# A change to a kernel

A Trainium2 kernel in Tile. Each change is traced through the code before it is run; then its result is given, and at the end why.

## The inputs

From the reference program:

~~~python
D_MODEL = 1024
BATCH = 1
SEQ = 1024
DEPTH = 1
DEC_BATCH = 1
DEC_SEQ = 1024
PAST_LEN = 128
N_MEM = 256
DA_HEADS = 4
DA_DH = D_MODEL // 16
DA_DV = 2 * DA_DH
DA_W = DA_HEADS * DA_DV
CV_W = D_MODEL // 4
CONV_K = 3
MX_HEADS = 4
MX_DH = D_MODEL // 16
MX_W = MX_HEADS * MX_DH
MIX_W = DA_W + CV_W + MX_W
QK_W = 2 * DA_HEADS * DA_DH
SPLITS = (QK_W, QK_W, DA_W, DA_W, CV_W, CV_W, CV_W, CV_W, MX_W, MX_W)
IN_W = sum(SPLITS)
ROPE_THETA = 500000.0
ROT_DIM = DA_DH // 4
Q_BLOCK = 128
ALPHA = (2 * DEPTH) ** 0.25
BETA = (8 * DEPTH) ** -0.25
LN_EPS = 1e-5
kernel_name = "hybrid_diffattn_shortconv_memxattn_encoder"
_first_inputs = setup_inputs
_narrow_inputs = setup_inputs
~~~

The reference program's inputs, by name, type and shape:

~~~text
x_prompt: float32 [1, 1024, 1024]
x_sample: float32 [1, 1024, 1024]
mem_prompt: float32 [1, 256, 1024]
mem_sample: float32 [1, 256, 1024]
in_ln_g: float32 [1024]
in_ln_b: float32 [1024]
w_in: float32 [1, 1024, 3584]
w_mem_kv: float32 [1, 1024, 512]
lam_q1: float32 [1, 64]
lam_k1: float32 [1, 64]
lam_q2: float32 [1, 64]
lam_k2: float32 [1, 64]
subln_g: float32 [1, 128]
conv_w: float32 [1, 3, 256]
w_o: float32 [1, 1024, 1024]
ln_g: float32 [1, 1024]
ln_b: float32 [1, 1024]
~~~

## The kernel

This version passes the check below. Parts that the changes do not touch are left out, as marked.

~~~python
import heapq
import math
from contextlib import ExitStack
import numpy as np
import concourse.bass as bass
import concourse.tile as tile
from concourse import mybir
from concourse.masks import make_identity
from concourse._compat import with_exitstack
F32 = mybir.dt.float32
F32R = mybir.dt.float32r
AF = mybir.ActivationFunctionType
ALU = mybir.AluOpType
AX = mybir.AxisListType
PSUM = bass.MemoryType.PSUM
DRAM = bass.MemoryType.DRAM
P = 128
D = 1024
S = 1024
HS = 512
KB = D // P
H = 4
DH = 64
NMEM = 256
ROT = 16
THETA = 500000.0
ALPHA = 2.0 ** 0.25
EPS = 1e-5
# ... lines 29 to 31 left out
CB, CC, CH, CG = 2048, 2304, 2560, 2816
QM, GM = 3072, 3328
MKV = 3584
X1, X2, X3 = 3000, 4200, 6200
PD = 1000
TX = (8600, 10600, 14400, 16400, 20500, 22500, 26500, 28500)
TN, TM = 2300, 4500
N0, N1 = 19700, 34000
P2 = 2000
WS = 2500, 5000
W0, W1 = 2500, 1500
LAG = 2200
FD = 800
# ... lines 45 to 50 stand in the diff
WD = 2600
SETS = (("Q", 4), ("K", 4), ("V", 4), ("G", 4), ("CB", 2), ("CC", 2), ("CH", 2), ("CG", 2),
        ("QM", 2), ("GM", 2), ("MK", 2), ("MV", 2))
TILE = {}
for _n, _c in SETS:
    for _j in range(_c):
        TILE[_n, _j] = len(TILE)
NT = len(TILE)
SWAP = list(range(8, 16)) + list(range(8)) + list(range(16, 32))
MEMORDER = (0, 2, 1, 3)
def rope_tables():
    inv = (np.float32(THETA) ** (-np.arange(0, ROT, 2, dtype=np.float32) / np.float32(ROT))).astype(np.float32)
    ang = np.arange(S, dtype=np.float32)[:, None] * inv[None, :]
    cos, sin = np.cos(ang).astype(np.float32).T, np.sin(ang).astype(np.float32).T
    out = np.zeros((P, 2, S), np.float32)
# ... lines 66 to 70 left out
class Flow:
    def __init__(self):
        self.t, self.n, self.due = 0.0, 0, []
    def pe(self, ns):
        self.t += ns
        while self.due and self.due[0][0] <= self.t:
            heapq.heappop(self.due)[2]()
    def after(self, ns, fn):
        done = []
        def once():
            if not done:
                done.append(True)
                fn()
        self.n += 1
        heapq.heappush(self.due, (self.t + ns, self.n, once))
        return once
# ... lines 87 to 91 left out
def encoder(ctx, tc, x0, x1, xt1, memt, wt, wo, cols, lam4, rope, ln_rows, y0, y1):
    nc = tc.nc
    X, Y = (x0, x1), (y0, y1)
    fl = Flow()
    after = fl.after
    ctx.enter_context(tc.manual_schedule())
    pool = ctx.enter_context(tc.tile_pool(name="sb", bufs=1))
    dram = ctx.enter_context(tc.tile_pool(name="dr", bufs=1, space=DRAM))
    psS = ctx.enter_context(tc.tile_pool(name="psS", bufs=2, space=PSUM))
# ... lines 101 to 103 left out
    BUFS = dict(wraw=2, wh=2, wl=2, kh=2, kl=2, qh=3, ql=3, vh=2, vl=2, e0=8, ev=5, gt=2, og=2, r0=4, small=16)
    def sb(shape, dt, tag, name):
        return pool.tile(shape, dt, tag=tag, name=name, bufs=BUFS.get(tag, 1))
    def bank(shape, name):
        return psX.tile(shape, F32, tag="x", name=name)
    dma = nc.sync.dma_start
    V, G, A, T = nc.vector, nc.gpsimd, nc.scalar, nc.tensor
    def hi_of(out, x, scale=1.0):
        G.tensor_scalar(out, x, scale, 1.0, op0=ALU.mult, op1=ALU.mult)
    def lo_of(out, x, hi, eng=None):
        (eng or V).tensor_tensor(out, x, hi.bitcast(F32), op=ALU.subtract)
    def flat(t, offset, ap):
        return bass.AP(tensor=t.tensor, offset=t.offset + offset, ap=ap)
    const = {}
    def constants():
        ident = const["ident"] = pool.tile([P, P], F32, name="ident")
        make_identity(nc, ident)
        ones = const["ones"] = pool.tile([P, 1], F32, name="ones")
        G.memset(ones, 1.0)
        mhalf = const["mhalf"] = pool.tile([P, 8], F32, name="mhalf")
        G.memset(mhalf, -0.5)
        ccol = const["ccol"] = pool.tile([P, 32], F32, name="ccol")
# ... lines 126 to 132 stand in the diff
        V.tensor_scalar(gain, ccol[:, 22:23], 0.5 * (1.0 - LAM_INIT), None, op0=ALU.mult)
        cwh = const["cwh"] = pool.tile([P, 2, 3], F32, name="cwh")
        V.tensor_scalar(cwh, ccol[:, 16:22].rearrange("p (j k) -> p j k", j=2), 0.5, None, op0=ALU.mult)
        lpr = sb([P, 2, DH], F32, "sq", "lpr")
        V.tensor_tensor(lpr[:, 0], lamt[:, 0], lamt[:, 1], op=ALU.mult)
        V.tensor_tensor(lpr[:, 1], lamt[:, 2], lamt[:, 3], op=ALU.mult)
        ls = pool.tile([P, 2], F32, name="ls")
        V.reduce_sum(ls, lpr, axis=AX.X)
        le = pool.tile([P, 2], F32, name="le")
        lam = pool.tile([P, 1], F32, name="lam")
        lamneg = const["lamneg"] = pool.tile([P, 1], F32, name="lamneg")
        def close():
            V.tensor_scalar(lam, le[:, 0:1], le[:, 1:2], LAM_INIT, op0=ALU.subtract, op1=ALU.add)
            V.tensor_scalar(lamneg, lam, -1.0, None, op0=ALU.mult)
        after(3000, lambda: A.activation(le, ls, AF.Exp))
        after(6000, close)
    def dt_(shape, name):
        return dram.tile(shape, F32, name=name)
    g_d = [dt_([H, P, S], f"gate{g}") for g in range(2)]
    gm_d = [dt_([2, P, S], f"gm{g}") for g in range(2)]
    km_d = dt_([2, P, 2 * NMEM], "km")
# ... lines 154 to 159 stand in the diff
    def new_hT(half):
        for k in range(KB):
            for n in "hl":
                hT[n, k, half] = sb([P, HS], F32R, f"{n}{k}_{half}", f"hT{n}{k}_{half}")
    def row_stats(g, t, xt):
        st = stats[g]
        bs = sb([P, 2, 6], F32, "small", "bs")
        for j in range(2):
            V.bn_stats(bs[:, j, :], xt[:, j * HS:(j + 1) * HS])
        mv = sb([P, 2], F32, "small", "mv")
        V.bn_aggr(mv, bs)
        nm = sb([P, 2], F32, "small", "nm")
        V.tensor_scalar(nm[:, 0:1], mv[:, 0:1], -1.0, None, op0=ALU.mult)
        V.tensor_scalar(nm[:, 1:2], mv[:, 1:2], EPS, None, op0=ALU.add)
        def finish():
            G.tensor_tensor(st[:, 1, t:t + 1], nm[:, 1:2], const["mhalf"][:, 0:1], op=ALU.pow)
            G.tensor_tensor(st[:, 0, t:t + 1], nm[:, 0:1], st[:, 1, t:t + 1], op=ALU.mult)
        after(PD, finish)
    xs = []
    def load_x(t):
        xs.append(sb([P, D], F32, ("kh", "kh", "kl", "kl", "cy", "th", "vh", "vl")[t], "x"))
        dma(xs[t], X[0][t * P:(t + 1) * P, :])
    def norm_tile(t):
        st = stats[0]
        A.activation(xs[t], xs[t], AF.Identity, bias=st[:, 0, t:t + 1], scale=st[:, 1, t:t + 1])
    def norm_transpose(half, kb):
        gcol, bcol = const["ccol"][:, 0:8], const["ccol"][:, 8:16]
        pt = psS.tile([P, S], F32, tag="s", name="pt")[:, 0:HS]
        for i in range(4):
            T.transpose(pt[:, i * P:(i + 1) * P], xs[4 * half + i][:, kb * P:(kb + 1) * P], const["ident"])
        hf = sb([P, HS], F32, "ev", "hf")
        A.activation(hf, pt, AF.Identity, bias=bcol[:, kb:kb + 1], scale=gcol[:, kb:kb + 1])
        hi_of(hT["h", kb, half], hf)
        lo_of(hT["l", kb, half], hf, hT["h", kb, half])
        fl.pe(440)
    def keep_stats():
        def turn():
            pw = bank([16, P], "pst")
            T.transpose(pw, stats[1].rearrange("p i t -> p (i t)"), const["ident"])
            rw = sb([16, P], F32, "ev", "strw")
            A.activation(rw, pw, AF.Copy)
            fl.pe(110)
            after(800, lambda: dma(st_d.rearrange("i (t c) -> (i t) c", c=P), rw))
        extra.append((fl.t, turn))
    def stats_step(t):
        x = sb([P, D], F32, "cu" if t % 2 else "cy", "xs")
        dma(x, X[1][t * P:(t + 1) * P, :])
# ... lines 207 to 211 left out
    def park_rows(half, kb):
        gcol, bcol = const["ccol"][:, 0:8], const["ccol"][:, 8:16]
        c = slice(half * HS, half * HS + HS)
        if kb == 0:
            rowsh[half] = sb([P, 2, HS], F32, "vm", "strow")
            dma(rowsh[half], flat(st_d, half * HS, [[0, P], [S, 2], [1, HS]]))
        rows, tag = rowsh[half], ("kmh", "kml")[kb % 2]
        x = sb([P, HS], F32, "ev", "xt")
        dma(x, xt1[kb * P:(kb + 1) * P, c])
# ... lines 221 to 225 left out
        def close():
            G.tensor_tensor(x, x, shift, op=ALU.add)
            hi = sb([P, HS], F32R, tag, "hhi")
            hi_of(hi, x)
            def low():
                V.tensor_tensor(x, x, hi.bitcast(F32), op=ALU.subtract)
                after(2000, lambda: dma(h_d[half][kb, 0], hi.bitcast(F32)))
                after(2000, lambda: dma(h_d[half][kb, 1], x))
            after(X3 - X2, low)
        after(X1, begin)
        after(X2, close)
    rowsh = {}
    def fetch_rows(half, gap):
        new_hT(half)
        def step(kb):
            for i, n in enumerate("hl"):
                dma(hT[n, kb, half].bitcast(F32), h_d[half][kb, i])
        for kb in range(KB):
            after(kb * gap, lambda kb=kb: step(kb))
    raws, split, parked, sets = {}, {}, {}, [0]
    def weights_load(key, c=slice(0, D)):
        if key in split:
            return
        if key in parked:
            tags = ("wh", "wl")
            if fillers.deep():
                sets[0] += 1
                tags = ("wraw", "wraw") if sets[0] % 3 == 1 else tags
            split[key] = [sb([P, D], F32R, t, "wp") for t in tags]
            for t, src in zip(split[key], parked[key]):
                dma(t.bitcast(F32), src)
            return
        if key not in raws:
            raws[key] = sb([P, D], F32, "wraw", "wraw")
        elif c.start == 0:
            return
        dma(raws[key][:, c], wt[TILE[key]][:, c])
    def weights_split(key, eng=None, parts=1):
        if key not in split:
            weights_load(key)
        if key not in split:
            raw = raws.pop(key)
            wh = sb([P, D], F32R, "wh", "wh")
            wl = sb([P, D], F32R, "wl", "wl")
            halves = [slice(i * HS, (i + 1) * HS) for i in range(2)]
            if parts > 1:
                for i, c in enumerate(halves):
                    if key[1] and i == 0:
                        A.activation(wh[:, c], raw[:, c], AF.Copy)
                    else:
                        hi_of(wh[:, c], raw[:, c])
                    lo_of(wl[:, c], raw[:, c], wh[:, c], V if key[1] and i == 0 else G)
            elif fillers.i < n_first:
                A.activation(wh, raw, AF.Copy) if fillers.i < 4 else hi_of(wh, raw)
                for c, e in zip(halves, (V, G)):
                    lo_of(wl[:, c], raw[:, c], wh[:, c], e)
            else:
                hi_of(wh, raw)
                if eng is V:
                    after(1500, lambda: lo_of(wl, raw, wh, V))
                else:
                    lo_of(wl, raw, wh, G)
            split[key] = wh, wl
            if fillers.i >= n_first - 5:
                pd = dt_([2, P, D], f"w{TILE[key]}")
                def park():
                    for d, t in zip(pd, (wh, wl)):
                        dma(d, t.bitcast(F32))
                    parked[key] = pd
                after(WP1 if fillers.i < n_first else WP, park)
    class Fillers:
# ... lines 297 to 307 stand in the diff
                if key is not None and (not out or out[-1] != key):
                    out.append(key)
                if len(out) == 3:
                    break
            return out
        def step(self):
            while not self.done() and self.items[self.i][0] == "do":
                self.items[self.i][1]()
                self.i += 1
# ... lines 317 to 324 stand in the diff
                    self.k = 0
                return True
            key = (name, j)
            if self.k == 0:
                keys = self.ahead(self.i)
                for old in [o for o in split if o not in (keys if self.deep() else keys[:2])]:
                    del split[old]
                weights_split(key)
                self.keys = keys
                self.ps = self.next_bank(f"p{name}")
            wh, wl = split[key]
            kb, ps = self.k, self.ps
            k = slice(kb * P, (kb + 1) * P)
            if name in ("MK", "MV"):
                hh, hl = memh[kb][:, 0], memh[kb][:, 1]
            else:
                hh, hl = hT["h", kb, half], hT["l", kb, half]
            T.matmul(ps, wh[:, k], hh, start=kb == 0, stop=False)
            T.matmul(ps, wh[:, k], hl, start=False, stop=False)
            T.matmul(ps, wl[:, k], hh, start=False, stop=kb == KB - 1)
            self.k += 1
            if self.k == 1:
                if self.i == 3:
                    after(2600, lambda key=self.keys[1]: weights_split(key))
                elif len(self.keys) > 1:
                    weights_split(self.keys[1], None if self.tiles[self.i] == self.tiles[self.i - 1] or self.i < n_first else V)
                if len(self.keys) > 2 and (self.keys[2] not in parked or self.deep()):
                    load = lambda key=self.keys[2]: weights_load(key)
                    load() if self.i < n_first else after(WD, load)
            if self.k == KB:
# ... lines 355 to 357 left out
            fl.pe(650)
            return True
        def next_bank(self, name):
            self.bank ^= 1
            return psF.tile([P, HS], F32, tag=f"f{self.bank}", name=name)
        def left(self):
            return sum(KB for it in self.items[self.i:] if it[0] != "do") - self.k
    def store(dst, src, ns=1500):
        after(ns, lambda: dma(dst, src))
    QT, KT = {}, {}
    def rotated(ps, half, scale, outs):
        c, r = slice(half * HS, half * HS + HS), const["rope"]
        sw = sb([P, HS], F32, "ev", "sw")
        V.stream_shuffle(sw, ps, SWAP)
        t = sb([P, HS], F32, "ev", "rt")
        V.tensor_tensor(t, ps, r[:, 0, c], op=ALU.mult)
        hi, lo = outs
        def join():
            G.tensor_tensor(sw, sw, r[:, 1, c], op=ALU.mult)
            G.tensor_tensor(t, t, sw, op=ALU.add)
            after(RD, lambda: A.activation(hi, t, AF.Copy, scale=scale))
            after(RD + 1000, lambda: V.scalar_tensor_tensor(
                lo, t, scale, hi.bitcast(F32), op0=ALU.mult, op1=ALU.subtract))
        after(1500, join)
    def evac_q(ps, j, g, half):
        QT[g, j, half] = [sb([P, HS], F32R, tag, tag) for tag in ("qh", "ql")]
# ... lines 384 to 386 left out
            KT[g, j] = [sb([P, S], F32R, tag, tag) for tag in ("kh", "kl")]
        rotated(ps, half, 1.0, [t[:, half * HS:half * HS + HS] for t in KT[g, j]])
    vhl = {}
    def evac_v(ps, j, g, half):
        s = sb([P, HS], F32, "ev", "vs")
        A.activation(s, ps, AF.Copy)
        if half == 0:
            vhl[g, j] = (sb([P, 8, P], F32R, "vh", "vh"), sb([P, 8, P], F32R, "vl", "vl"))
        vh, vl = (t[:, 4 * half:4 * half + 4, :] for t in vhl[g, j])
# ... lines 396 to 399 left out
            vt = sb([P, 4, P], F32, "ev", "vt")
# ... lines 401 to 405 left out
    def silu2(out, ps):
        th = sb([P, HS], F32, "ev", "tanh")
        A.activation(th, ps, AF.Tanh, scale=0.5)
        V.scalar_tensor_tensor(out, th, 1.0, ps, op0=ALU.add, op1=ALU.mult)
    def evac_gate(dst):
        def go(ps, j, g, half):
            s = sb([P, HS], F32, "ev", "gs")
            silu2(s, ps)
            store(dst[g][j, :, half * HS:half * HS + HS], s, 2500)
        return go
    def evac_qm(ps, j, g, half):
        if j:
            hi, lo = [sb([P, HS], F32R, tag, tag) for tag in ("qh", "ql")]
        else:
            if half == 0:
                cv["qm"] = [sb([P, S], F32R, tag, tag) for tag in ("kh", "kl")]
            hi, lo = [t[:, half * HS:half * HS + HS] for t in cv["qm"]]
        QT[g, "m", j, half] = hi, lo
        t = sb([P, HS], F32, "ev", "qms")
        A.activation(t, ps, AF.Copy, scale=QSCALE)
# ... lines 426 to 429 left out
        s = sb([P, HS], F32, "ev", "ccs")
# ... lines 431 to 450 left out
        V.tensor_tensor(y, ps, y, op=ALU.mult)
    def evac_cg(ps, j, g, half):
        s2 = sb([P, HS], F32, "ev", "s2")
# ... lines 454 to 459 left out
    memh, mraw = [], []
    def load_mem(kb):
        if kb % 2 == 0:
            mraw.append(sb([P, 2, HS], F32, ("th", "tl", "cu", "e1")[kb // 2], "mraw"))
        raw = mraw[kb // 2][:, kb % 2]
        dma(raw, memt[kb])
        memh.append([sb([P, 2, HS], F32R, "e0", "memh"), raw])
    def split_mem(kb):
        t, raw = memh[kb]
# ... lines 469 to 472 left out
        s = sb([P, HS], F32, "ev", "mks")
# ... lines 474 to 476 left out
        s = sb([P, HS], F32, "ev", "mvs")
# ... lines 478 to 482 left out
            o = sb([P, 4, P], F32, "ev", "mvo")
# ... lines 484 to 498 left out
    class Job:
        def __init__(self, g, h, half):
            self.g, self.h, self.half = g, h, half
            self.mem = h is None
            self.tiles, self.late = [], []
        def load_memory(self):
            g = self.g
            self.kraw = sb([P, 2, NMEM], F32, "ev", "kmraw")
            dma(self.kraw, km_d.rearrange("j p c -> p j c")[:, :, g * NMEM:(g + 1) * NMEM])
            self.vraw = sb([P, 2, NMEM], F32, "ev", "vmraw")
            dma(self.vraw, vm_d[2 * g:2 * g + 2].rearrange("t p c -> p t c"))
        def split_memory(self):
            kh, kl = sb([P, 2, NMEM], F32R, "kmh", "kmh"), sb([P, 2, NMEM], F32R, "kml", "kml")
            A.activation(kh, self.kraw, AF.Copy)
            v = sb([P, 8, 2, DH], F32R, "vm", "vmst")
            raw = self.vraw.rearrange("p t (h d) -> p (t h) d", d=DH)
# ... lines 515 to 521 left out
        def load_gates(self):
            self.gt = []
            for p in range(2 if self.mem else 1):
                gt = sb([P, HS], F32, "gt", "gt")
                src = gm_d[self.g][p] if self.mem else g_d[self.g][self.h]
                dma(gt, src[:, self.half * HS:self.half * HS + HS])
                self.gt.append(gt)
        def score(self, qt):
# ... lines 530 to 542 left out
            sm = sb([P, 2], F32, "small", "sm")
            mx = sb([P, 2], F32, "small", "mx")
# ... lines 545 to 548 left out
            r = sb([P, 2], F32, "small", "r")
            def combine():
                st = sb([P, 1], F32, "small", "ssum")
# ... lines 552 to 558 left out
        def score_mem(self, qt):
            ps = psS.tile([P, S], F32, tag="s", name="ps")
            kh, kl = self.k
            for j in range(2):
                qh, ql = QT[self.g, "m", j, self.half]
# ... lines 564 to 568 left out
            mx = sb([P, 4], F32, "small", "mxm")
            V.tensor_reduce(mx, ps.rearrange("p (h m) -> p h m", h=4), AX.X, ALU.max, negate=True)
            e = sb([P, S], F32, "e0", "em")
            sm = sb([P, 4], F32, "small", "smm")
# ... lines 573 to 575 left out
            r = sb([P, 4], F32, "small", "rm")
# ... lines 577 to 585 left out
        def turn(self, s):
# ... lines 587 to 594 left out
            th = sb([P, S], F32R, "th", "th")
            tl = sb([P, S], F32R, "tl", "tl")
            def halves():
# ... lines 598 to 601 left out
        def av(self, s):
            while len(self.t) > 2:
                fn = self.t[2]
                self.t = self.t[:2]
                fn()
            th, tl = self.t
            if s == 0 or self.mem:
                self.po = psO.tile([P, HS], F32, tag="o", name="po")
            for u in range(2):
# ... lines 611 to 615 left out
                else:
                    k, end = 2 * s + u, s == 3 and u == 1
                    vh, vl = vhl[self.g, self.h]
# ... lines 619 to 626 left out
        def end_mem(self, h):
            po, p, r0 = self.po, h // 2, (h % 2) * DH
            if h % 2 == 0:
                self.og = sb([P, HS], F32, "og", "ogm")
            og = self.og
            A.activation(og[r0:r0 + DH, :], po[DH:P, :], AF.Copy)
            V.tensor_tensor(og[r0:r0 + DH, :], po[0:DH, :], og[r0:r0 + DH, :], op=ALU.add)
            if h % 2 == 1:
                gt = self.gt[p]
                V.scalar_tensor_tensor(og, og, 0.5, gt, op0=ALU.mult, op1=ALU.mult)
                store(mix_d[self.g][self.half][6 + p], og)
        def end_head(self):
# ... lines 639 to 641 left out
            self.og = sb([P, HS], F32, "og", "og")
            V.scalar_tensor_tensor(self.og, po, const["gain"], self.gt[0], op0=ALU.mult, op1=ALU.mult)
            extra.append((fl.t + 5000, self.rms))
        def rms(self):
            pr = bank([P, 4], "pr")
            for i in range(4):
                T.matmul(pr[:, i:i + 1], self.sq[:, i * P:(i + 1) * P], const["ones"], start=True, stop=True)
            ms, r0 = sb([P, 4], F32, "small", "ms"), self.r0
            V.scalar_tensor_tensor(ms, pr, 1.0 / P, r0, op0=ALU.mult, op1=ALU.mult)
            rs = sb([P, 4], F32, "small", "rs")
            G.tensor_tensor(ms, ms, r0, op=ALU.mult)
            G.tensor_scalar(ms, ms, 1.0, EPS, op0=ALU.mult, op1=ALU.add)
            G.tensor_tensor(ms, ms, const["mhalf"][:, 0:4], op=ALU.pow)
            G.tensor_tensor(rs, ms, r0, op=ALU.mult)
            g, h, half, og = self.g, self.h, self.half, self.og
            rd = dram.tile([4, P], F32, name=f"rd{g}_{h}_{half}")
            def rows():
                pw = bank([4, P], "pw")
                T.transpose(pw, rs, const["ident"])
                rw = sb([4, P], F32, "sq", "rw")
                V.tensor_copy(rw, pw)
                fl.pe(110)
                after(2500, lambda: dma(rd, rw))
                after(9000, lambda: spread())
                def spread():
                    self.rb = sb([P, HS], F32, "sq", "rb")
                    dma(self.rb, flat(rd, 0, [[0, P], [1, HS]]))
                def fin():
                    G.tensor_tensor(og, og, self.rb, op=ALU.mult)
                    store(mix_d[g][half][h], og)
                after(13500, fin)
            extra.append((fl.t + 6000, rows))
            fl.pe(100)
    def job_steps(job, prev, prev2, nxt):
        out = []
        memory = nxt and nxt.mem and not job.mem
        for s in range(4):
            if not job.mem:
                out.append([lambda s=s: job.score(s)])
            else:
                out.append([lambda i=i: job.score(i) for i in (s, s + 1)] if s % 2 == 0 else [])
            if s == 0 and prev2:
                out[-1].append(lambda: prev2.av(3))
            if s and prev:
                out[-1].append(lambda s=s: prev.av(s - 1))
            if prev and s == (0 if prev.mem else 1):
                out[-1].append(lambda: after(GD, prev.load_gates))
            out += [[], [lambda s=s: prev.turn(s)] if prev else [], [], [], []]
            if s == 1 and memory:
                out[-1].append(nxt.load_memory)
            out.append([])
            if s == 2 and memory:
                out[-1].append(nxt.split_memory)
            if s == 3 and nxt and nxt.mem and job.mem:
                out[-1].append(lambda: (setattr(nxt, "k", job.k), setattr(nxt, "v", job.v)))
        return out
    def run(steps, until):
        total = fillers.left() - sum(KB for it in fillers.items[until:] if it[0] != "do")
        done = 0
        for n, step in enumerate(steps):
            for fn in step:
                fn()
            while done < total * (n + 1) // len(steps):
# ... lines 705 to 753 stand in the diff
                self.late()
            wh, wl = W[kb, n]
            for ti, (a, b) in enumerate(((self.mh, wh), (self.mh, wl), (self.ml, wh))):
                T.matmul(self.ps, a[:, kb, :], b, start=kb == 0 and ti == 0, stop=kb == KB - 1 and ti == 2)
# ... lines 758 to 794 stand in the diff
        [(0, "CG1", both), (0, last, (0,))], [(0, last, (1,))],
# ... lines 796 to 802 stand in the diff
    n_first = len(its)
    until = []
    for group in plan:
# ... lines 806 to 839 stand in the diff
    a, b = slice(0, HS), slice(HS, D)
    weights_load(("MK", 0), a)
    load_mem(0)
    weights_load(("MK", 0), b)
    for kb in range(1, KB):
        load_mem(kb)
    weights_load(("MK", 1), a)
    weights_load(("MK", 1), b)
    weights_split(("MK", 0), parts=2)
    weights_load(("MV", 0))
    load_x(0)
    constants()
    load_x(1)
    for kb in range(KB):
        split_mem(kb)
    weights_split(("MK", 1), parts=2)
# ... lines 856 to 860 left out
    for t in range(8):
        if t > 3:
            after((11500, 12000, 16800, 17000)[t - 4], lambda t=t: load_x(t))
        after(TX[t], lambda t=t: row_stats(0, t, xs[t]))
        after(TX[t] + (TN if t < 4 else TM), lambda t=t: norm_tile(t))
    after(18000, lambda: dma(const["rope"], rope))
    after(40000, small_constants)
    for kb in range(KB):
        early.append((N0 + 800 * kb, lambda kb=kb: norm_transpose(0, kb)))
    for kb in range(KB):
        early.append((N1 + 1500 * kb, lambda kb=kb: norm_transpose(1, kb)))
    while fillers.i < n_first:
        fillers.step()
        run_extra()
        while early and early[0][0] <= fl.t:
            early.pop(0)[1]()
    prev = prev2 = None
    for n, job in enumerate(jobs):
        if n == 19:
            load_wo(0, W0)
        if n < 2:
            for i in range(4):
# ... lines 883 to 888 stand in the diff
        run(job_steps(job, prev, prev2, jobs[n + 1] if n + 1 < len(jobs) else None), until[n])
        prev, prev2 = job, prev
    for s in range(4):
        prev.av(s - 1) if s else prev2.av(3)
        if s == 0:
            after(GD, prev.load_gates)
        for k in range(2):
            fillers.step()
            run_extra()
        prev.turn(s)
        for k in range(7):
# ... lines 900 to 905 stand in the diff
def kernel(x_prompt, x_sample, mem_prompt, mem_sample, in_ln_g, in_ln_b, w_in, w_mem_kv,
           lam_q1, lam_k1, lam_q2, lam_k2, subln_g, conv_w, w_o, ln_g, ln_b):
    import concourse.bacc as bacc
    from concourse.bass_utils import run_bass_kernel_spmd
    def a(v):
        return np.asarray(v)
    w = np.concatenate([a(w_in)[0], a(w_mem_kv)[0]], axis=1)
    wt = w.reshape(KB, P, NT, P).transpose(2, 1, 0, 3).reshape(NT, P, KB * P)
    memt = np.concatenate([a(mem_prompt)[0].T, a(mem_sample)[0].T], axis=1).reshape(KB, P, 2 * NMEM)
    cols = np.zeros((P, 32), np.float32)
    cols[:, 0:8] = a(in_ln_g).reshape(KB, P).T
    cols[:, 8:16] = a(in_ln_b).reshape(KB, P).T
    cols[:, 16:22] = a(conv_w)[0].reshape(3, 2, P).transpose(2, 1, 0).reshape(P, 6)
    cols[:, 22] = a(subln_g)[0]
    lam4 = np.concatenate([a(lam_q1), a(lam_k1), a(lam_q2), a(lam_k2)], axis=0)
    ln_rows = np.stack([a(in_ln_g), a(in_ln_b), a(ln_g).reshape(-1), a(ln_b).reshape(-1)])
    arrays = {
        "x0": a(x_prompt)[0], "x1": a(x_sample)[0], "xt1": a(x_sample)[0].T, "memt": memt, "wt": wt,
        "wo": a(w_o)[0], "cols": cols, "lam4": lam4, "rope": rope_tables(), "ln_rows": ln_rows,
    }
    arrays = {f"in_{n}": np.ascontiguousarray(v) for n, v in arrays.items()}
    nc = bacc.Bacc("TRN2", target_bir_lowering=False, num_devices=1, dynamic_dma_scratch_size=1024)
    args = [nc.dram_tensor(n, v.shape, mybir.dt.from_np(v.dtype), kind="ExternalInput").ap() for n, v in arrays.items()]
    args += [nc.dram_tensor(f"out_{i}", (S, D), F32, kind="ExternalOutput").ap() for i in range(2)]
# ... lines 930 to 932 left out
    return tuple(r.results[0][f"out_{i}"].reshape(1, S, D) for i in range(2))
~~~

## The check

Each version is built for the chip and then run in the instruction-level simulator with its race detector on. The run must end, and the outputs must be finite and agree with the reference within bounds. A version can fail by a data race, a semaphore race, a deadlock, NaN or inf, wrong values, a read of memory that it has not written, or a refusal by the build. The simulator fills memory that was never written with NaN and refuses most reads of bytes that still belong to an earlier tile. Tile gives a tile its slot at its first write; tiles of one tag take their slots in the order in which the code first writes them, while other ready work may be reordered; a deadlock over slots is found when the kernel is built.

## Change 1, to the kernel above

~~~diff
--- before.py
+++ after.py
@@ -45,6 +45,7 @@
 RD = 2500
 MD = 800
 XB = 2600
+RP = 162000
 WP, WP1 = 4500, 9000
 PARK, PGAP = (0, 3, 6, 9, 12, 16), 12000
 GD = 3500
@@ -126,7 +127,7 @@
         dma(ccol, cols)
         lamt = const["lamt"] = sb([P, 4, DH], F32, "gt", "lamt")
         dma(lamt, flat(lam4, 0, [[0, P], [DH, 4], [1, DH]]))
-        const["rope"] = pool.tile([P, 2, S], F32, name="ropet")
+        const["rope"] = sb([P, 2, S], F32, "rope", "ropet")
     def small_constants():
         ccol, lamt = const["ccol"], const["lamt"]
         gain = const["gain"] = pool.tile([P, 1], F32, name="gain")
@@ -154,6 +155,9 @@
     vm_d = dt_([4, P, NMEM], "vm")
     mix_d = [[dt_([KB, P, HS], f"mix{g}_{i}") for i in range(2)] for g in range(2)]
     st_d = dt_([2, S], "stat")
+    wo_d = dt_([KB, 2, 2, P, HS], "wo")
+    wt_d = dt_([4, 4, 2, P, HS], "wot")
+    r_d = [dt_([S, D], f"res{g}") for g in range(2)]
     h_d = [dt_([KB, 2, P, HS], f"h{i}") for i in range(2)]
     stats = [pool.tile([P, 2, 8], F32, name=f"st{g}") for g in range(2)]
     hT, W = {}, {}
@@ -297,11 +301,11 @@
         def __init__(self, items):
             self.items = items
             self.i = self.k = self.bank = 0
-            self.tiles = [(it[0], it[1]) if it[0] not in ("do", "out") else None for it in items]
+            self.tiles = [(it[0], it[1]) if it[0] not in ("do", "out", "pair") else None for it in items]
         def done(self):
             return self.i >= len(self.items)
         def deep(self):
-            return until[7] <= self.i < until[17]
+            return until[7] <= self.i < until[9]
         def ahead(self, i):
             out = []
             for key in self.tiles[i:]:
@@ -317,8 +321,15 @@
             if self.done():
                 return False
             name, j, g, half = self.items[self.i]
+            if name == "pair":
+                pairs[j].step(self.k // 4, self.k % 4)
+                self.k += 1
+                if self.k == 28:
+                    self.i += 1
+                    self.k = 0
+                return True
             if name == "out":
-                outs[8 * g + j].passes(half, self.k)
+                outs[j].passes(half, self.k)
                 self.k += 1
                 if self.k == KB:
                     self.i += 1
@@ -705,49 +716,145 @@
                 fillers.step()
                 done += 1
                 run_extra()
+    def park_unit(n, x, dst):
+        hi = sb([P, HS], F32R, ("kmh", "kml")[n % 2], "whi")
+        hi_of(hi, x)
+        after(1500, lambda: V.tensor_tensor(x, x, hi.bitcast(F32), op=ALU.subtract))
+        def out():
+            dma(dst[0], hi.bitcast(F32))
+            dma(dst[1], x)
+        after(3800, out)
+    def park_wo(r):
+        def block(t, kb, n):
+            dma(t, wo[kb * P:(kb + 1) * P, n * HS:(n + 1) * HS])
+            return t
+        def new():
+            return sb([P, HS], F32, "ev", "wob")
+        xx = sb([P, 2, HS], F32, "vm", "wox")
+        b11, b12 = block(xx[:, 0], r, 0), block(xx[:, 1], r, 1)
+        def sums():
+            yy, t2 = sb([P, 2, HS], F32, "wraw", "woy"), new()
+            b22, b21 = block(yy[:, 0], r + 4, 1), block(yy[:, 1], r + 4, 0)
+            def go():
+                V.tensor_tensor(b22, b22, b12, op=ALU.subtract)
+                G.tensor_tensor(b12, b12, b11, op=ALU.subtract)
+                V.tensor_tensor(t2, b22, b11, op=ALU.add)
+                V.tensor_tensor(b21, b21, t2, op=ALU.subtract)
+                for i, (x, dst) in enumerate(((b22, wt_d[2, r]), (t2, wt_d[1, r]), (b21, wt_d[3, r]),
+                                              (b12, wt_d[0, r]), (b11, wo_d[r, 0]))):
+                    after(1500 + 2200 * i, lambda i=i, x=x, dst=dst: park_unit(i, x, dst))
+            after(5000, go)
+        after(1000, sums)
+        for i, (kb, n) in enumerate(((r, 1), (r + 4, 0), (r + 4, 1))):
+            def alone(i=i, kb=kb, n=n):
+                x = block(new(), kb, n)
+                after(4000, lambda: park_unit(i + 1, x, wo_d[kb, n]))
+            after(21000 + 3500 * i, alone)
+    resid = {}
+    def park_residual(i):
+        if i == 0:
+            ag = resid["g"] = sb([P, D], F32, "vm", "ag")
+            dma(ag, flat(ln_rows, 0, [[0, P], [1, D]]))
+            resid["b"] = [sb([P, HS], F32, ("kmh", "kml")[n], "ab") for n in range(2)]
+            for n in range(2):
+                dma(resid["b"][n], flat(ln_rows, D + n * HS, [[0, P], [1, HS]]))
+            def scale():
+                for r in (ag, *resid["b"]):
+                    G.tensor_scalar(r, r, ALPHA, 1.0, op0=ALU.mult, op1=ALU.mult)
+            after(3500, scale)
+        g, t = i // 8, i % 8
+        x = sb([P, D], F32, "wraw", "xres")
+        dma(x, X[g][t * P:(t + 1) * P, :])
+        st = stats[g]
+        after(4000, lambda: A.activation(x, x, AF.Identity, bias=st[:, 0, t:t + 1], scale=st[:, 1, t:t + 1]))
+        after(5500, lambda: V.tensor_tensor(x, x, resid["g"], op=ALU.mult))
+        for n in range(2):
+            c = slice(n * HS, n * HS + HS)
+            after(7000, lambda n=n, c=c: G.tensor_tensor(x[:, c], x[:, c], resid["b"][n], op=ALU.add))
+        after(10500, lambda: dma(r_d[g][t * P:(t + 1) * P, :], x))
     def load_wo(n, gap):
         def step(kb):
-            raw = sb([P, HS], F32, "ev", "woraw")
-            dma(raw, wo[kb * P:(kb + 1) * P, n * HS:(n + 1) * HS])
-            wh = sb([P, HS], F32R, f"h{kb}_{n}", f"woh{kb}_{n}")
-            wl = sb([P, HS], F32R, f"l{kb}_{n}", f"wol{kb}_{n}")
-            W[kb, n] = wh, wl
-            def split():
-                hi_of(wh, raw)
-                after(1200, lambda: lo_of(wl, raw, wh))
-            after(WS[n], split)
+            W[kb, n] = [sb([P, HS], F32R, f"{s}{kb}_{n}", f"wo{s}{kb}_{n}") for s in "hl"]
+            for t, src in zip(W[kb, n], wo_d[kb, n]):
+                dma(t.bitcast(F32), src)
         for kb in range(KB):
             after(kb * gap, lambda kb=kb: step(kb))
-    W["rows"] = []
+    def load_sums(i, tags):
+        ts = [[sb([P, 2, HS], F32R, tag, "wot") for j in range(2)] for tag in tags]
+        for j in range(2):
+            for s in range(2):
+                dma(ts[s][j].bitcast(F32), wt_d[i, 2 * j:2 * j + 2, s].rearrange("r p c -> p r c"))
+        W["T", i] = [[ts[s][r // 2][:, r % 2] for s in range(2)] for r in range(4)]
     def load_rows():
-        i = len(W["rows"])
-        for tag in ("wh", "wl"):
-            r = sb([P, D], F32, tag, f"lnrow{i}")
-            dma(r, flat(ln_rows, len(W["rows"]) * D, [[0, P], [1, D]]))
-            W["rows"].append(r)
+        for name, tag, i in (("lg", "qh", 2), ("lb", "ql", 3)):
+            W[name] = [sb([P, HS], F32, tag, name) for n in range(2)]
+            for n in range(2):
+                dma(W[name][n], flat(ln_rows, i * D + n * HS, [[0, P], [1, HS]]))
+    def load_mix(g, t, tag):
+        mr = sb([P, KB, P], F32, tag, "mraw")
+        dma(mr, mix_d[g][t // 4].rearrange("k p c -> p k c")[:, :, (t % 4) * P:(t % 4 + 1) * P])
+        return mr
+    def residuals(g, p):
+        i = (4 * g + p) % 3
+        if i == 0:
+            both = sb([P, 2, D], F32, "rope", "xr")
+            xs = [both[:, 0], both[:, 1]]
+        else:
+            xs = [sb([P, D], F32, tag, "xr") for tag in (("cu", "cy"), ("e1", "vm"))[i - 1]]
+        for j, x in enumerate(xs):
+            dma(x, r_d[g][(2 * p + j) * P:(2 * p + j + 1) * P, :])
+        return xs
+    def stat_of(y, n, bs):
+        if n == 0 and bs[0] is None:
+            bs[0] = sb([P, 2, 6], F32, "small", "bso")
+        V.bn_stats(bs[0][:, n, :], y[:, n * HS:n * HS + HS])
+    def normalise(g, t, y, bs, mixed):
+        mv = sb([P, 2], F32, "small", "mvo")
+        V.bn_aggr(mv, bs)
+        ve = sb([P, 1], F32, "small", "veo")
+        G.tensor_scalar(ve, mv[:, 1:2], 1.0, EPS, op0=ALU.mult, op1=ALU.add)
+        G.tensor_tensor(ve, ve, const["mhalf"][:, 0:1], op=ALU.pow)
+        halves = [slice(n * HS, n * HS + HS) for n in range(2)]
+        def out(c):
+            dst = Y[g][t * P:(t + 1) * P, c]
+            if g == 0 and t < 4:
+                store(dst, y[:, c], 3000)
+            else:
+                A.dma_start(dst, y[:, c])
+        def centre(n, c):
+            V.scalar_tensor_tensor(y[:, c], y[:, c], mv[:, 0:1], W["lg"][n], op0=ALU.subtract, op1=ALU.mult)
+        def scale(n, c):
+            V.scalar_tensor_tensor(y[:, c], y[:, c], ve, W["lb"][n], op0=ALU.mult, op1=ALU.add)
+            out(c)
+        def close(n, c):
+            G.tensor_tensor(y[:, c], y[:, c], W["lb"][n], op=ALU.add)
+            after(2000, lambda: out(c))
+        if not mixed:
+            for n, c in enumerate(halves):
+                after(FD * n, lambda n=n, c=c: centre(n, c))
+                after(FD * (2 + n), lambda n=n, c=c: scale(n, c))
+            return
+        nb = sb([P, 1], F32, "small", "nbo")
+        G.tensor_tensor(nb, mv[:, 0:1], ve, op=ALU.mult)
+        G.tensor_scalar(nb, nb, -1.0, 1.0, op0=ALU.mult, op1=ALU.mult)
+        after(1500, lambda: A.activation(y, y, AF.Identity, bias=nb, scale=ve))
+        for n, c in enumerate(halves):
+            after(2800 + FD * n, lambda n=n, c=c: V.tensor_tensor(y[:, c], y[:, c], W["lg"][n], op=ALU.mult))
+            after(4000 + 1700 * n, lambda n=n, c=c: close(n, c))
     class Out:
         def __init__(self, g, t):
             self.g, self.t = g, t
+            self.bs = [None]
         def load(self):
-            g, t = self.g, self.t
-            self.mr = sb([P, KB, P], F32, "wraw", "mraw")
-            dma(self.mr, mix_d[g][t // 4].rearrange("k p c -> p k c")[:, :, (t % 4) * P:(t % 4 + 1) * P])
-            self.xt = sb([P, D], F32, ("kh", "kl", "cu", "cy", "e1", "kh", "e0", "e0")[t] if g == 0 else "e0", "xr")
-            dma(self.xt, X[g][t * P:(t + 1) * P, :])
+            self.mr = load_mix(self.g, self.t, "wraw")
+        def residual(self):
+            xs = residuals(self.g, self.t // 2)
+            outs[self.t].xt, outs[self.t + 1].xt = xs
         def prepare(self):
-            tags = ("e1", "kl") if (self.g, self.t) == (0, 1) else ("vh", "vl")
-            self.mh = sb([P, KB, P], F32R, tags[0], "mixh")
+            self.mh = sb([P, KB, P], F32R, "vh", "mixh")
             A.activation(self.mh, self.mr, AF.Copy)
-            self.ml = sb([P, KB, P], F32R, tags[1], "mixl")
+            self.ml = sb([P, KB, P], F32R, "vl", "mixl")
             self.late = after(1500, lambda: lo_of(self.ml, self.mr, self.mh))
-        def residual(self):
-            xt, st = self.xt, stats[self.g]
-            ag, ab = W["rows"][0:2]
-            A.activation(xt, xt, AF.Identity, bias=st[:, 0, self.t:self.t + 1], scale=st[:, 1, self.t:self.t + 1])
-            after(1000, lambda: V.tensor_tensor(xt, xt, ag, op=ALU.mult))
-            for n in range(2):
-                c = slice(n * HS, n * HS + HS)
-                after(2200 + 2000 * n, lambda c=c: G.tensor_tensor(xt[:, c], xt[:, c], ab[:, c], op=ALU.add))
         def passes(self, n, kb):
             if kb == 0:
                 self.ps = fillers.next_bank("pout")
@@ -758,37 +865,112 @@
             if kb == KB - 1:
                 c = slice(n * HS, n * HS + HS)
                 V.tensor_tensor(self.xt[:, c], self.ps, self.xt[:, c], op=ALU.add)
-                if n == 0:
-                    self.bs = sb([P, 2, 6], F32, "small", "bso")
-                V.bn_stats(self.bs[:, n, :], self.xt[:, c])
+                stat_of(self.xt, n, self.bs)
                 if n == 1:
-                    self.finish()
+                    normalise(self.g, self.t, self.xt, self.bs[0], False)
             fl.pe(650)
-        def finish(self):
-            lg, lb = W["rows"][2:4]
-            mv = sb([P, 2], F32, "small", "mvo")
-            V.bn_aggr(mv, self.bs)
-            ve = sb([P, 1], F32, "small", "veo")
-            G.tensor_scalar(ve, mv[:, 1:2], 1.0, EPS, op0=ALU.mult, op1=ALU.add)
-            G.tensor_tensor(ve, ve, const["mhalf"][:, 0:1], op=ALU.pow)
-            y = self.xt
-            def centre(c):
-                V.scalar_tensor_tensor(y[:, c], y[:, c], mv[:, 0:1], lg[:, c], op0=ALU.subtract, op1=ALU.mult)
-            def scale(c):
-                V.scalar_tensor_tensor(y[:, c], y[:, c], ve, lb[:, c], op0=ALU.mult, op1=ALU.add)
-                dst = Y[self.g][self.t * P:(self.t + 1) * P, c]
-                if self.g == 0 and self.t < 4:
-                    store(dst, y[:, c], 3000)
-                else:
-                    A.dma_start(dst, y[:, c])
-            for n in range(2):
-                c = slice(n * HS, n * HS + HS)
-                after(FD * n, lambda c=c: centre(c))
-                after(FD * (2 + n), lambda c=c: scale(c))
+    class Pair:
+        ORDER = (("A", 0, 0, None), ("S12", 1, 1, 1), ("A", 1, 0, None), ("S12", 0, 2, 0), ("S34", 0, 3, 2), ("S34", 1, 2, None),
+                 ("A22", 0, 3, 3))
+        def __init__(self, g, p):
+            self.g, self.p = g, p
+            self.bs = [None], [None]
+            self.ops = {}
+        def load(self):
+            self.mr = [load_mix(self.g, 2 * self.p + j, ("wh", "wl")[j]).rearrange("p k c -> p (k c)") for j in range(2)]
+            self.x = residuals(self.g, self.p)
+        def sums(self):
+            lo, hi = slice(0, HS), slice(HS, D)
+            m1, m2 = self.mr
+            self.s = [sb([P, HS], F32, tag, "sums") for tag in ("gt", "gt", "og", "og")]
+            s1, s2, s3, s4 = self.s
+            G.tensor_tensor(s1, m2[:, lo], m2[:, hi], op=ALU.add)
+            G.tensor_tensor(s2, s1, m1[:, lo], op=ALU.subtract)
+            def rest():
+                G.tensor_tensor(s3, m1[:, lo], m2[:, lo], op=ALU.subtract)
+                G.tensor_tensor(s4, m1[:, hi], s2, op=ALU.subtract)
+            self.rest = after(4000, rest)
+        def splits(self, name):
+            if name == "A":
+                hi, lo = sb([P, D], F32R, "wh", "ah"), sb([P, D], F32R, "wl", "al")
+                parts = [(slice(0, D), self.mr[0])]
+            elif name == "A22":
+                hi, lo = sb([P, HS], F32R, "kmh", "a2h"), sb([P, HS], F32R, "kml", "a2l")
+                parts = [(slice(0, HS), self.mr[1][:, HS:])]
+            else:
+                tags = ("wraw", "wraw") if name == "S12" else ("th", "tl")
+                hi, lo = [sb([P, D], F32R, tag, "sh") for tag in tags]
+                if name == "S34":
+                    self.rest()
+                i = 0 if name == "S12" else 2
+                parts = [(slice(j * HS, j * HS + HS), self.s[i + j]) for j in range(2)]
+            for c, x in parts:
+                A.activation(hi[:, c], x, AF.Copy)
+                lo_of(lo[:, c], x, hi[:, c])
+            self.ops[name] = hi, lo
+        def step(self, i, kk):
+            nxt = self.nxt
+            name, half, bank_, ti = self.ORDER[i]
+            if kk == 0:
+                if i == 0:
+                    self.f = [fillers.next_bank("pa"), fillers.next_bank("pb")]
+                if i == 3:
+                    s = psS.tile([P, S], F32, tag="s", name="pcd")
+                    self.f += [s[:, 0:HS], s[:, HS:S]]
+                if i == 1 and nxt:
+                    nxt.load()
+            ps = self.f[bank_]
+            b = W["T", ti][kk] if ti is not None else W[((0, 0), None, (4, 0), None, None, (4, 1))[i][0] + kk, (0, 0, 0, 0, 0, 1)[i]]
+            ah, al = [t[:, half * HS + kk * P:half * HS + (kk + 1) * P] for t in self.ops[name]]
+            first = i in (0, 1, 3, 4) and kk == 0
+            for n, (x, y) in enumerate(((ah, b[0]), (ah, b[1]), (al, b[0]))):
+                T.matmul(ps, x, y, start=first and n == 0, stop=kk == 3 and n == 2)
+            fl.pe(650)
+            if kk == 3:
+                self.after_product(i)
+        def after_product(self, i):
+            nxt, f, (x1, x2) = self.nxt, self.f, self.x
+            lo, hi = slice(0, HS), slice(HS, D)
+            if i == 0:
+                self.s1 = sb([P, HS], F32, "ev", "s1")
+                A.activation(self.s1, f[0], AF.Copy)
+            if i == 1:
+                self.u = sb([P, HS], F32, "ev", "u")
+                V.tensor_tensor(self.u, f[1], self.s1, op=ALU.add)
+                G.tensor_tensor(x1[:, hi], x1[:, hi], self.u, op=ALU.add)
+                G.tensor_tensor(x2[:, lo], x2[:, lo], self.u, op=ALU.add)
+            if i == 2:
+                V.tensor_tensor(x1[:, lo], f[0], x1[:, lo], op=ALU.add)
+                stat_of(x1, 0, self.bs[0])
+                if nxt:
+                    nxt.sums()
+                    nxt.splits("A")
+            if i == 3:
+                self.s5 = sb([P, HS], F32, "ev", "s5")
+                A.activation(self.s5, f[2], AF.Copy)
+                G.tensor_tensor(x2[:, hi], x2[:, hi], self.s5, op=ALU.add)
+                if nxt:
+                    nxt.splits("S12")
+            if i == 4:
+                w = sb([P, HS], F32, "ev", "w7")
+                V.tensor_tensor(w, f[3], self.u, op=ALU.add)
+                V.tensor_tensor(x2[:, hi], x2[:, hi], w, op=ALU.add)
+            if i == 5:
+                V.tensor_tensor(x1[:, hi], f[2], x1[:, hi], op=ALU.add)
+                stat_of(x1, 1, self.bs[0])
+                normalise(self.g, 2 * self.p, x1, self.bs[0][0], False)
+            if i == 6:
+                V.tensor_tensor(x2[:, lo], f[3], x2[:, lo], op=ALU.add)
+                stat_of(x2, 0, self.bs[1])
+                stat_of(x2, 1, self.bs[1])
+                normalise(self.g, 2 * self.p + 1, x2, self.bs[1][0], nxt is not None)
+                if nxt:
+                    nxt.splits("S34")
+                    nxt.splits("A22")
     def items(g, names, halves):
         return [(n.rstrip("0123456789"), int(n.lstrip("BCGHKMQV") or 0), g, half)
                 for n in names.split() for half in halves]
-    both, last, tail = (0, 1), "G3 QM0 QM1 GM0 GM1", "GM0 GM1 CB1 CG1"
+    both, last, ends = (0, 1), "G3 QM0 QM1 GM0 GM1", "GM0 GM1 CB1 CG1"
     plan = [
         [(0, "V0 G0", (1,)), (0, "K1", both)], [(0, "Q1 V1 CC0", both)], [(0, "G1 CH0 CB0", both)],
         [(0, "CG0 Q2 K2 V2", both)], [(0, "G2 CC1 CH1", both)], [(0, "CB1 Q3 K3 V3", both)],
@@ -796,7 +978,7 @@
         [(1, "Q0 K0 V0 G0 G1", (0,))], [(1, "G1 G0 V0 K0 Q0", (1,))],
         [(1, "K1 V1", both)], [(1, "Q1 CC0", both)], [(1, "CH0 CB0", both)], [(1, "Q2 K2 V2", both)],
         [(1, "G2 CG0", both)], [(1, "Q3 K3 V3", both)], [(1, "G3 QM0", both), (1, "QM1", (0,))],
-        [(1, "QM1", (1,)), (1, "CC1 CH1", both)], [(1, tail, (0,))], [(1, tail, (1,))],
+        [(1, "QM1", (1,)), (1, "CC1 CH1", both)], [(1, ends, (0,))], [(1, ends, (1,))],
     ]
     its = [("MK", 0, 0, 0), ("MK", 1, 0, 0), ("MV", 0, 0, 0), ("MV", 1, 0, 0)]
     its += items(0, "V0 G0 Q0 K0", (0,)) + items(0, "K0 Q0", (1,))
@@ -806,34 +988,31 @@
         for g, names, halves in group:
             its += items(g, names, halves)
         until.append(len(its))
-    outs = [Out(g, t) for g in range(2) for t in range(8)]
+    outs = [Out(0, t) for t in range(4)]
+    pairs = [Pair(0, 2), Pair(0, 3)] + [Pair(1, p) for p in range(4)]
+    for p, q in zip(pairs, pairs[1:] + [None]):
+        p.nxt = q
     def start_out():
         outs[0].load()
         outs[1].load()
+        outs[0].residual()
         after(4000, outs[0].prepare)
-    def rows_out():
-        load_rows()
-        after(3000, lambda: [G.tensor_scalar(r, r, ALPHA, 1.0, op0=ALU.mult, op1=ALU.mult) for r in W["rows"][:2]])
-        after(4000, outs[0].residual)
-    def ahead(t, what, ns=0):
-        def go():
-            for w in what.split():
-                after(ns, getattr(outs[t], w)) if ns else getattr(outs[t], w)()
-        return ("do", go)
+    def do(fn, ns=0):
+        return ("do", (lambda: after(ns, fn)) if ns else fn)
+    tail = []
+    def tail_done():
+        assert tail, "the sums' buffers are not free yet"
     n_last = len(its) - 1
-    its[n_last:] = [("do", rows_out), its[n_last], ("do", load_rows), ("do", outs[1].prepare), ("do", lambda: load_wo(1, W1))]
-    its[n_last - 1:n_last - 1] = [("do", lambda: after(1500, start_out))]
+    its[n_last + 1:] = [do(outs[1].prepare), do(lambda: load_wo(1, W1)), do(lambda: load_sums(2, ("kh", "kl")))]
+    its[n_last - 1:n_last - 1] = [do(start_out, 1500)]
     until[-1] = len(its)
-    its += [ahead(2, "load"), ("out", 0, 0, 0), ahead(1, "residual"), ahead(2, "prepare", P2), ("out", 1, 0, 0), ahead(2, "residual"),
-            ahead(3, "load"), ("out", 2, 0, 0), ("out", 0, 0, 1), ahead(3, "prepare residual"), ahead(4, "load"),
-            ("out", 1, 0, 1), ("out", 2, 0, 1)]
-    for t in range(3, 16):
-        its += [("out", t % 8, t // 8, 0)]
-        if t < 15:
-            its += [ahead(t + 1, "prepare residual")]
-        if t < 14:
-            its += [ahead(t + 2, "load")]
-        its += [("out", t % 8, t // 8, 1)]
+    its += [do(outs[2].load), ("out", 0, 0, 0), do(outs[2].prepare, P2), do(outs[2].residual), ("out", 1, 0, 0), do(load_rows),
+            ("out", 2, 0, 0), ("out", 0, 0, 1), do(outs[3].load), ("out", 1, 0, 1), do(outs[3].prepare), do(pairs[0].load),
+            ("out", 2, 0, 1), do(tail_done), ("out", 3, 0, 0), do(lambda: load_sums(1, ("e0", "e0"))), do(lambda: load_sums(0, ("e0", "e0"))),
+            do(pairs[0].sums), do(lambda: pairs[0].splits("A"), 3000), do(lambda: pairs[0].splits("S12"), 4500),
+            do(lambda: pairs[0].splits("S34"), 6000), do(lambda: pairs[0].splits("A22"), 7000),
+            ("out", 3, 0, 1), do(lambda: load_sums(3, ("vh", "vl")))]
+    its += [("pair", i, 0, 0) for i in range(len(pairs))]
     fillers = Fillers(its)
     early = []
     jobs = [Job(g, h, half) for g in range(2) for h in (0, 1, 2, 3, None) for half in range(2)]
@@ -883,6 +1062,11 @@
                 after(1000 + 8000 * i, lambda t=4 * n + i: stats_step(t))
         if n in (7, 8):
             fetch_rows(n - 7, 2500)
+        if n == 11:
+            for r in range(4):
+                after(6000 + 38000 * r, lambda r=r: park_wo(r))
+            for i in range(16):
+                after(RP + 6000 * i, lambda i=i: park_residual(i))
         if 2 <= n <= 6:
             for i in range(PARK[n - 2], PARK[n - 1]):
                 after(1500 + PGAP * (i - PARK[n - 2]), lambda i=i: park_rows(i // KB, i % KB))
@@ -900,6 +1084,7 @@
             fillers.step()
             run_extra()
     prev.av(3)
+    tail.append(True)
     while not fillers.done():
         fillers.step()
     fl.flush()
~~~

### Trace

1. Diff in order.
 - `RP`: a new delay constant.
 - `const["rope"]`: moves to the one-slot tag "rope".
 - `wo_d`, `wt_d`, `r_d`: new DRAM tiles.
 - Fillers: `deep()` now ends at `until[9]`. A "pair" item takes 28 steps, and "out" indexes `outs[j]`.
 - `park_unit`, `park_wo`, `park_residual`: staging through kmh, kml, vm, wraw and ev.
 - `load_wo`: reads parked halves. `load_sums` takes kh/kl, e0 or vh/vl; `load_rows` takes qh/ql.
 - `residuals`: rope, cu/cy or e1/vm.
 - `Out.prepare`: always tags vh and vl.
 - `Pair`: seven products over four banks.
 - The item list, `tail`, and parking calls at n == 11.

2. Is the seven-product arithmetic right? Take M1 = [A11 A12], M2 = [A21 A22]. `park_wo` makes b22 = B22-B12 (T3), b12 = B12-B11 (T1), t2 = T3+B11 (T2), b21 = B21-T2 (-T4). They go to `wt_d[2]`, `[0]`, `[1]`, `[3]`. `sums` gives S1 = A21+A22, S2 = S1-A11, S3 = A11-A21, S4 = A12-S2.
 The products by `ORDER` are f0 = A11·B11, f1 = S2·T2, f0 += A12·B21, f2 = S1·T1, f3 = S3·T3, f2 += S4·B22, f3 += A22·(-T4). With u = f1+s1, x1 lo gets f0 and x1 hi gets u+f2. x2 hi gets u+S3·T3+S1·T1, and x2 lo gets u+S3·T3-A22·T4. This is the Winograd form with the correct signs.

3. Are the weight indices right? For i = 0, kk = 3 the key is W[3, 0]; for i = 2, kk = 0 it is W[4, 0]; for i = 5, kk = 3 it is W[7, 1]. For i = 6, `ti` is 3, so the short tuple is never indexed. `load_sums` puts r = 3 at `ts[s][1][:, 1]`, which came from `wt_d[i, 2:4, s]`, row 3. Each matches its writer.

4. Do the accumulation flags hold? `first` is true for i in (0,1,3,4) at kk = 0 only, so i = 2, 5 and 6 add to finished partial sums. f2 and f3 are separate 2 KiB halves of one [128, 1024] fp32 tile, one bank each. The Trainium skill's page "PSUM — Partial Sum Buffer" says that the start flag clears bits for a whole bank and the quadrants written, and that a synchronised read in mid-group is allowed. Neither start at i = 3 or i = 4 touches the other's bank.

5. Do a pair's slots recycle? The next `load` runs at i = 1, after all splits of the old mr are issued. wh holds mr and ah, two slots. `nxt.splits("A")` comes after i = 2, the last read of ah. S12 fills both wraw slots and is replaced after i = 3, its last read. S34 (th, tl) and A22 (kmh, kml) are replaced after i = 6. gt and og hold two sums each, whose readers are issued before the next sums. The cycle closes.

6. Is `pairs[0].load` early for tag vm, which the last memory job still reads? The visible tail loop makes 4 × (2+7) steps at most by its printed calls, 36 if each of the seven calls steps. The four "out" items before ("out",1,0,1) take 32, so that item ends at step 40 and the load comes at step 41. `prev.av(3)` is issued by then, so vm can be released. The inner loop body is partly left out, but `tail_done` also guards the later buffers.

7. `residuals` rotates over (4g+p) % 3. Outs 0 and 1 take "rope", after the last Q3/K3 evacuation, since `start_out` sits before the last two items of the final group. Outs 2 and 3 take cu and cy; pair (0,2) takes e1 and vm; pair (0,3) returns to rope after outs 0 and 1 finish. No overlap shows here.

8. Now `Out.prepare`. The old lines were `tags = ("e1", "kl") if (self.g, self.t) == (0, 1) else ("vh", "vl")`; the new ones are `sb([P, KB, P], F32R, "vh", "mixh")` and "vl" for every t. `BUFS` says `vh=2, vl=2` and is not changed. How many mixh tiles are live at once? The new items are:
 - `outs[0].prepare` from `start_out`; `outs[1].prepare` just after the last projection item;
 - ("out",0,0,0); `do(outs[2].prepare, P2)`; ("out",1,0,0); ("out",2,0,0);
 - ("out",0,0,1); ("out",1,0,1); prepare 3; ("out",2,0,1).
 The fields are name, j, g, half, so the second read of outs[0].mh is in ("out",0,0,1), behind ("out",2,0,0).

9. Slots by hand: mixh0 takes one vh slot, once head 2's vh is free. mixh1 takes the other, once head 3's is free after `prev2.av(3)`. mixh2 is the third and needs mixh0's slot. Its first writer is `A.activation(self.mh, self.mr, AF.Copy)`, fired 2000 ns into ("out",1,0,0), or later if that delay slips. A slot comes free only when every accessor of the old tile is done, and mixh0's accessors include the eight rounds of ("out",0,0,1), which read `a[:, kb, :]` with a = self.mh.

10. Could PE reach those first? On the PE queue ("out",2,0,0) stands before ("out",0,0,1), and its matmuls read mixh2. The kernel enters `tc.manual_schedule()`, so the issue order is as written, and the skill's TensorE page says that matmuls start and complete in program order. The cycle is: mixh2 write waits for mixh0's release; that waits for ("out",0,0,1); that waits behind ("out",2,0,0); that waits for mixh2. The vl tiles close the same cycle.

11. Is there an escape through another slot or a shorter life? Tiles of tag vh use only its two slots, and no copy of mixh0 is made for half 1; `passes` uses self.mh for both halves. In the old code mixh1 lay in e1, so tiles 0 and 2 alone filled vh. That third place is gone while the interleaved order stays.

12. Remaining places, briefly. mraw has two wraw slots for three tiles, but mr0 is last read by `late`, before or at its first pass, so it frees. Whether the parking at n = 11 keeps clear of other vm, kmh and wraw tiles depends partly on lines left out. All GpSimd operands in the new code are SBUF tiles; PSUM is read by V and A only.

13. Weighing: the algebra, banks and pair recycling hold. The one firm fault is three live mixed tiles on two-slot tags with the third needed before the first is finished. It does not depend on timing and should be met when the kernel is built, as a slot deadlock. A race in the parking code is only a possibility and would come later.

Verdict before the run: it deadlocks (chance of passing: 8 in 100).

### Result

The version deadlocked.

~~~text
DeadlockException: Deadlock detected!
Tile mixh_9653 (needed by I-9654, InstActivation from kernel.py::855) is waiting for a slot of tag 'vh' of pool 'sb' (bufs=2); all of that tag's slots are held by mixh_9489, mixh_9548.
If the tiles on a line above must be live at the same time, raise bufs= for their tag or give some of them another tag.
  line 1115, in kernel: with tile.TileContext(nc) as tc:
~~~

## Trying a fix

Steps 9 and 10 found it: mixh_9653 is the third tile, held off by mixh_9489 and mixh_9548 on the two slots of vh. Tile 1 needs another home; e0 suits, because kl goes to load_sums(2) and e0 receives sums only after outs[1] ends.

~~~diff
--- before.py
+++ after.py
@@ -852,7 +852,8 @@
             outs[self.t].xt, outs[self.t + 1].xt = xs
         def prepare(self):
-            self.mh = sb([P, KB, P], F32R, "vh", "mixh")
+            tags = ("e0", "e0") if self.t == 1 else ("vh", "vl")
+            self.mh = sb([P, KB, P], F32R, tags[0], "mixh")
             A.activation(self.mh, self.mr, AF.Copy)
-            self.ml = sb([P, KB, P], F32R, "vl", "mixl")
+            self.ml = sb([P, KB, P], F32R, tags[1], "mixl")
             self.late = after(1500, lambda: lo_of(self.ml, self.mr, self.mh))
         def passes(self, n, kb):
~~~

Tiles 0 and 2 now fill vh and vl, and tile 3 follows tile 0. Tile 1 needs two of eight e0 slots: job 19 keeps four em tiles, and job 18's four are past their turns. The eight sum tiles come after ("out", 1, 0, 1), and e0 grows by nothing. A later deadlock, race or delay slip among the new pairs may have been hidden, since the build stopped before them. Chance of passing: 77 in 100.

The patched version stopped with an error in the simulator.

~~~text
RuntimeError: I-10072: start=False matmul into pa_10018 outside an open accumulation group in that PSUM bank (none started, already stopped, or the data belongs to another group): missing start=True?
~~~

### A second try, on top of the first

The slot deadlock is gone; a fault behind it shows. I-10072 is a start=False matmul into pa_10018, the first bank of a `Pair`. Product 0 ends with `stop=kk == 3 and n == 2`, yet product 2 goes on in `f[0]` without a start, as `first` names only 0, 1, 3 and 4. Products 5 and 6 do the same to `f[2]` and `f[3]`, stopped by 3 and 4. Holding groups open would have ScalarE and VectorE read them unstopped, at `s1`, `s5` and `w`. A repair that needs no such read gives each product its own group and adds the earlier value in SBUF: `s1` to `x1` low, `s5` to `x1` high, `w` to `x2` low. As `w` already holds `u`, the separate addition of `u` to `x2` low goes.

~~~diff
--- before.py
+++ after.py
@@ -924,5 +924,5 @@
             b = W["T", ti][kk] if ti is not None else W[((0, 0), None, (4, 0), None, None, (4, 1))[i][0] + kk, (0, 0, 0, 0, 0, 1)[i]]
             ah, al = [t[:, half * HS + kk * P:half * HS + (kk + 1) * P] for t in self.ops[name]]
-            first = i in (0, 1, 3, 4) and kk == 0
+            first = kk == 0
             for n, (x, y) in enumerate(((ah, b[0]), (ah, b[1]), (al, b[0]))):
                 T.matmul(ps, x, y, start=first and n == 0, stop=kk == 3 and n == 2)
@@ -936,9 +936,9 @@
                 self.s1 = sb([P, HS], F32, "ev", "s1")
                 A.activation(self.s1, f[0], AF.Copy)
+                G.tensor_tensor(x1[:, lo], x1[:, lo], self.s1, op=ALU.add)
             if i == 1:
                 self.u = sb([P, HS], F32, "ev", "u")
                 V.tensor_tensor(self.u, f[1], self.s1, op=ALU.add)
                 G.tensor_tensor(x1[:, hi], x1[:, hi], self.u, op=ALU.add)
-                G.tensor_tensor(x2[:, lo], x2[:, lo], self.u, op=ALU.add)
             if i == 2:
                 V.tensor_tensor(x1[:, lo], f[0], x1[:, lo], op=ALU.add)
@@ -950,4 +950,5 @@
                 self.s5 = sb([P, HS], F32, "ev", "s5")
                 A.activation(self.s5, f[2], AF.Copy)
+                G.tensor_tensor(x1[:, hi], x1[:, hi], self.s5, op=ALU.add)
                 G.tensor_tensor(x2[:, hi], x2[:, hi], self.s5, op=ALU.add)
                 if nxt:
@@ -957,4 +958,5 @@
                 V.tensor_tensor(w, f[3], self.u, op=ALU.add)
                 V.tensor_tensor(x2[:, hi], x2[:, hi], w, op=ALU.add)
+                V.tensor_tensor(x2[:, lo], x2[:, lo], w, op=ALU.add)
             if i == 5:
                 V.tensor_tensor(x1[:, hi], f[2], x1[:, hi], op=ALU.add)
~~~

Every product now starts and stops its own group, and each old value is read before its bank restarts. The four quarters keep their sums: `x1` low takes both parts of `f[0]`, `x1` high takes `u` and both of `f[2]`, `x2` low takes `w` and the second part of `f[3]`. No tile is added. What remains is risk elsewhere: rounding in the sums against the bounds, or a race in the parking or the output that the stop hid. Chance of passing: 85 in 100.

The patched version passed the check.

The run confirms that tile 1 fits e0 and that products given their own groups pass in the simulator; the patched version was not run on a chip. For the check this cures both faults: the third mixed tile has a slot, and no product adds to a stopped group. Given up is PSUM accumulation between products, for two more SBUF additions net. Stopping each bank at its last product instead was not tried.

## Why change 1 failed

A tag's slot comes free only after the last reader of its tile, and readers on TensorE follow the order that the code writes under `tc.manual_schedule()`. A tile for which every slot of its tag waits on readers queued behind its own therefore never gets one. The rule comes from the first message and that order. The kernel before the change had the same interleaving, but `("e1", "kl") if (self.g, self.t) == (0, 1)` kept tile 1 elsewhere.

The runs showed a second rule: with matmul calls written as in this kernel, the simulator refuses a `start=False` matmul into a bank whose group has already had its `stop`. Product 2 was refused, and products 5 and 6 are written in the same way. The Trainium skill's page "PSUM — Partial Sum Buffer" says that the last-matmul flag had no observable effect on hardware, so the refusal is the simulator's own; by that page the written-bits would still have made those products add. The second try therefore meets the simulator's rule and does not mend a fault that the chip would show. The kernel before the change had no such products: each group in `passes` starts and stops once.

On a chip. The build stops while the instructions are being ordered, so no program exists and nothing reaches a chip.

The trace in hindsight. The forecast of a deadlock was right. Steps 8 to 11 decided it, by counting three live tiles against two slots and following the TensorE order.

One count is false. Step 12 says "two wraw slots for three tiles", but outs 0 to 3 all load `mraw` there, four tiles.

Step 6 also says that the inner loop body is partly left out, which is false: lines 900 and 901 stand in the last hunk of the diff and are `fillers.step()` and `run_extra()`, so each of the seven rounds steps once and the count of 36 holds. Step 12 rests partly on left-out lines.

Step 4 checked the clearing of bits, not the simulator's check on adding after `stop`, and the first try's run was refused there. So step 13's "one firm fault" was one too few for this check. The patched version supports the parking, the pair recycling and the algebra in the simulator, though its sums are made by partly different additions.

To carry over. When a change moves one of several interleaved tiles onto a shared tag, list the first write and last read of each in issue order and compare the number live at once with `bufs`, including second-half readers that stand behind the newcomer's own readers. Where several products add up in one PSUM bank, check `stop` as well as `start`: with matmul calls written as in this kernel, a product that adds after a `stop` is refused by the simulator.
